# A change to a kernel

A Trainium2 kernel in raw Bass. Each change is traced through the code before it is run; then its result is given, and at the end why.

## The inputs

From the reference program:

~~~python
D_MODEL = 1024
BATCH = 1
SEQ = 256
DEPTH = 1
N_HEADS = 8
HEAD_DIM = 128
ATTN_WIDTH = N_HEADS * HEAD_DIM
ROPE_THETA = 10000.0
IDX_HEADS = 8
IDX_DIM = 64
IDX_TOPK_MAX = 256
Q_BLOCK = 32
SGU_GROUPS = 8
SGU_WIDTH = 1024
SGU_GROUP_DIM = SGU_WIDTH // SGU_GROUPS
CHUNK = 128
N_GROUPS = 4
EXPERTS_PER_GROUP = 8
N_EXPERTS = N_GROUPS * EXPERTS_PER_GROUP
TOP_K_INNER = 2
D_EXPERT = 256
NORM_EPS = 1e-6
SPLIT_SIZES = (ATTN_WIDTH, ATTN_WIDTH, ATTN_WIDTH,
               IDX_HEADS * IDX_DIM, IDX_DIM, IDX_HEADS,
               SGU_WIDTH, SGU_WIDTH,
               D_MODEL, D_MODEL)
D_IN_PROJ = sum(SPLIT_SIZES)
HEAD_DIM_2 = 64
A_HEADS = 4
B_HEADS = 4
C_HEADS = 8
C_KV_HEADS = 2
A_W = A_HEADS * HEAD_DIM_2
B_W = B_HEADS * HEAD_DIM_2
C_QW = C_HEADS * HEAD_DIM_2
C_KVW = C_KV_HEADS * HEAD_DIM_2
N_BRANCH = 3
IN_SIZES = (A_W, A_W, A_W, B_W, B_W, B_W, B_HEADS, C_QW, C_KVW, C_KVW, D_MODEL, D_MODEL, D_MODEL)
IN_COLS = sum(IN_SIZES)
MOBA_BLOCK = 256
def setup_inputs(seed=0):
    out = dict(first_inputs(seed))
    for name, value in second_inputs(seed + 1).items():
        if name != "x":
            out[name + "_2"] = value
    return out
def setup_inputs(seed=0):
    import zlib
    import numpy as np
    out = dict(_drawn_inputs(seed))
    spreads = {}
    factors = {'sgu_norm_g': 2.796,
     'b_router_group': 4.862,
     'b_router_expert': 3.831,
     'ln1_2': 2.712,
     'sinks_2': 5.041,
     'conv_b_2': 3.824,
     'ln2_2': 3.273}
    for name, (base, spread) in spreads.items():
        noise = np.random.default_rng([zlib.crc32(name.encode()), seed]).standard_normal(out[name].shape)
        drawn = base * np.exp(spread * noise) if base else spread * noise
        out[name] = __import__('jax').numpy.asarray(drawn.astype(out[name].dtype))
    for name, factor in factors.items():
        out[name] = (out[name] * factor).astype(out[name].dtype)
    return out
~~~

## The kernel

This version passes the check below. Parts that the changes do not touch are left out, as marked.

~~~python
import numpy as np
import concourse.bass as bass
from concourse import mybir
from contextlib import ExitStack
P = 128
S = 256
NT = S // P
D = 1024
KT = D // P
HEADS = 8
IDX_HEADS = 8
IDX_DIM = 64
# ... lines 13 to 15 left out
EXPERTS = 32
FE = 256
BANK = 512
UNIT = 512
STAGES = 2
QUAD = 4
TOPK_ROUNDS = SELECT // 8
POOL_SPLITS = (("pc", 0),)
CAP = P // QUAD
QUADS = EXPERTS // QUAD
# ... lines 26 to 29 left out
WIDTH = {"kiwi": P, "vvf": 388, "qbkc": 384}
# ... lines 31 to 38 left out
VA0, QB0, FB0, QC0, KC0, VC0, GATE0 = 512, 768, 1536, 1540, 2052, 2180, 2308
C_G1, C_SGU, C_LN1, C_LN2, C_CONVB, C_TAP0, C_TAP1, C_TAP2 = 0, 8, 16, 24, 32, 76, 120, 164
# ... lines 41 to 67 left out
    def unit(name, i, fills, dmas=1):
# ... lines 69 to 155 left out
    units_one = len(units)
    for half in range(2):
        steps.append({"op": "split", "unit": units_one, "half": half})
    for half in range(2):
# ... lines 160 to 239 left out
        after = next(n for n, s in enumerate(steps) if (s.get("kind"), s.get("i")) == behind)
# ... lines 241 to 251 left out
    for half in range(2):
# ... lines 253 to 256 left out
    counts, where = {"pj": 0, "at": 0}, {}
# ... lines 258 to 275 left out
def two_blocks(nc, a, out):
# ... lines 277 to 280 left out
    units, units_one, steps, counts, where = schedule()
    ctx = ExitStack()
    with ctx:
# ... lines 284 to 287 left out
        r32 = mybir.dt.float32r
# ... lines 289 to 292 left out
        def at_kib(name, kib, shape, dt=fp32):
            return nc.alloc_sbuf_tensor_at(name, shape, dt, offset=base + int(kib * KIB))
# ... lines 295 to 304 left out
        x_hi = at_kib("x_hi", 104, [P, KT, S], r32)
        x_lo = at_kib("x_lo", 112, [P, KT, S], r32)
# ... lines 307 to 331 left out
        wide_g = at_kib("wide_g", 0, [P, D])
# ... lines 333 to 362 left out
        forget = [v_tok[:, 0, 640:D], v_tok[:, 1, 640:D], qk[:, 13 * S:13 * S + 384], qk[:, 13 * S + 384:16 * S]]
# ... lines 364 to 366 left out
        vec = at_kib("vec", 204, [P, 216])
        small = at_kib("small", 204.875, [P, 288])
        r_row = at_kib("r_row", 206, [P, S])
        w_forget = at_kib("w_forget", 207.125, [P, KT, HEADS_B])
# ... lines 371 to 379 stand in the diff
            return small[:, used[0] - n:used[0]]
        iota32 = cell(CAP)
# ... lines 382 to 390 left out
        npass_i = cell(1).bitcast(i32)
# ... lines 392 to 406 left out
        spread = qk[:, 512:768]
        xg = [qk[:, c:c + D].rearrange("p (k c) -> p k c", k=KT) for c in (768, 2560)]
        silu_g, act_tok = qk[:, 1792:2048], qk[:, 2048:2304]
        act_feat = qk[:, 2304:2560].rearrange("p (f c) -> p f c", f=2)
        y_slots = [qk[:, c:c + D] for c in (768, 2560)]
# ... lines 412 to 415 left out
        ps = ctx.enter_context(nc.psum_tensor("ps", [P, 8, BANK], fp32))
# ... lines 417 to 419 left out
        first_in, first_hi = [sem("first_in0"), sem("first_in1")], sem("first_hi")
        scat0, left_scat, rstd2_ready = sem("scat0"), sem("left_scat"), sem("rstd2_ready")
# ... lines 422 to 432 left out
        bias_out, bias_in, normf_in, lnf_in, out_done = sem("bias_out"), sem("bias_in"), sem("normf_in"), sem("lnf_in"), sem("out_done")
        pj_full, at_full = sem("pj_full"), sem("at_full")
# ... lines 435 to 440 left out
        xf_act, xf_dve = sem("xf_act"), sem("xf_dve")
# ... lines 442 to 454 left out
        up_last_in, down_last_in = sem("up_last_in"), [sem("down_last_in0"), sem("down_last_in1")]
        pick_ready, gate_pick_ready = sem("pick_ready"), sem("gate_pick_ready")
        gather_a, gather_b, spread_full, spread_ready = sem("gather_a"), sem("gather_b"), sem("spread_full"), sem("spread_ready")
        xg_a, xg_b, up_a, up_full = sem("xg_a"), sem("xg_b"), sem("up_a"), sem("up_full")
        silu_ready, act_ready, act_tr, actf_ready = sem("silu_ready"), sem("act_ready"), sem("act_tr"), sem("actf_ready")
        down_a, down_b, y_a, y_b, scattered = sem("down_a"), sem("down_b"), sem("y_a"), sem("y_b"), sem("scattered")
# ... lines 461 to 478 left out
        def pj_wait_free(eng, n):
            if n >= 4:
                eng.wait_ge(pj_free[n % 4], n // 4)
# ... lines 482 to 495 left out
        def norm_bank(i, b):
            if i == 0:
                return (1, 2, 3, 5)[b]
            at = next(n for n, s in enumerate(steps) if s["op"] == "norm" and s["i"] == i)
            after = next(s for s in steps[at:] if s["op"] in ("pj", "ffn"))
            return (after.get("n", 0) + b) % 4
        def wait_split(eng, n, half=1):
            done = [s for s in steps if s["op"] == "split" and (s["unit"], s["half"]) <= (n, half)]
            pool = sum(s["pool"] for s in done)
            first = 2 if n > 0 else half + 1
            eng.wait_ge(lo_ready, first + len(done) - pool)
            if pool:
                eng.wait_ge(pool_lo_ready, pool)
# ... lines 509 to 518 left out
        def split_pair(n):
            if n < units_one:
                return w_hi[:, n % STAGES, :], w_lo[:, n % STAGES, :]
            return ff_pair(n % STAGES)
# ... lines 523 to 526 left out
        def staged3(n, cols=UNIT):
            return staged(n)[:, 0:KT * cols].rearrange("p (k c) -> p k c", c=cols)
        def parts(pair, cols=UNIT):
            return [w[:, 0:KT * UNIT // cols * cols].rearrange("p (k c) -> p k c", c=cols) for w in pair]
        def first_parts(half):
            ks, cols = slice(half * KT // 2, (half + 1) * KT // 2), WIDTH["vvf"]
            hi, lo = parts(split_pair(units_one), cols)
# ... lines 534 to 565 left out
        def expert_up(p, half, j, last=False):
# ... lines 567 to 577 left out
        def expert_down(p, j, last=False):
            if last:
                return down_last[j]
            if p == 0:
                return moe_down[:, j, :, :]
            return (down_odd_a if j < 2 else down_odd_b)[:, j % 2, :, :]
        def out2(h):
            kind, qt, _, half, _, _ = head2(h)
            return slice(half * HD2, half * HD2 + HD2), {"a": qt, "b": qt - 2, "c": qt - 4}[kind]
        @block.sync
        def _(eng):
            w_in = a["w_in"][0].rearrange("(k p) n -> p k n", p=P)
            w_in2 = a["w_in_2"][0].rearrange("(k p) n -> p k n", p=P)
            wa = a["w_branch_a"][0].rearrange("(k p) n -> p k n", p=P)
            wb = a["w_branch_b"][0].rearrange("(k p) n -> p k n", p=P)
# ... lines 593 to 598 stand in the diff
                if name == "kiwi":
                    eng.dma_start(staged3(n, P), w_in[:, :, KI0:KI0 + P]).then_inc(full, 16)
                elif name in first:
                    c = first[name] + i * UNIT
                    eng.dma_start(staged3(n), w_in[:, :, c:c + UNIT]).then_inc(full, 16)
                elif name in ("wa", "wb", "wo", "wo2"):
# ... lines 605 to 615 stand in the diff
                    eng.dma_start(dst[:, :, 256:384], w_in2[:, :, KC0:KC0 + 128]).then_inc(full, 16)
                elif name == "qka":
                    for half in range(2):
                        ks = slice(half * KT // 2, (half + 1) * KT // 2)
                        eng.dma_start(staged3(n)[:, ks, :], w_in2[:, ks, 0:UNIT]).then_inc((second_in, full)[half], 16)
                elif name == "kbvb":
                    eng.dma_start(staged3(n), w_in2[:, :, 1024:1024 + UNIT]).then_inc(full, 16)
                elif name == "qc":
                    dst = staged(n).rearrange("p (k i j c) -> p k i j c", k=KT, j=2, c=HD2)
                    src = w_in2[:, :, QC0:QC0 + UNIT].rearrange("p k (j i c) -> p k j i c", j=2, c=HD2)
                    for j in range(2):
                        for k in range(KT):
                            eng.dma_start(dst[:, k, :, j, :], src[:, k, j, :, :]).then_inc(full, 16)
                elif name == "g2":
                    c = GATE0 + i * UNIT
                    eng.dma_start(staged3(n), w_in2[:, :, c:c + UNIT]).then_inc(full, 16)
                elif name == "pab":
                    dst = staged(n).rearrange("p (k c) -> p k c", c=D)
                    eng.dma_start(dst[:, 0:2, :], a["w_pa_2"][0].rearrange("(k p) n -> p k n", p=P)).then_inc(full, 16)
                    eng.dma_start(dst[:, 2:4, :], a["w_pb_2"][0].rearrange("(k p) n -> p k n", p=P)).then_inc(full, 16)
                elif name == "pc":
                    dst = staged(n).rearrange("p (k c) -> p k c", c=D)
# ... lines 638 to 666 left out
            w_down = a["w_expert_out"][0].rearrange("e (p f) n -> p e f n", p=P)
            low, high = range(0, 2), range(2, 4)
# ... lines 669 to 686 left out
            def load_rest(it0):
                def next_quad(i, p):
                    eng.wait_ge(up_a, i * 2 + 1 + p + it0)
                    load_up(i * 2 + 2 + p, p, 0)
                    eng.wait_ge(up_full, i * 2 + 1 + p + it0)
# ... lines 692 to 694 left out
                    eng.wait_ge(down_b, i * 2 + 1 + p + it0)
                with eng.Fori(0, QUADS // 2 - 2) as i:
# ... lines 697 to 699 left out
                next_quad(QUADS // 2 - 2, 0)
                load_down(QUADS - 2, 0)
                eng.wait_ge(up_a, QUADS - 2 + it0)
                load_up(QUADS - 2, 0, 1, last=True)
                eng.wait_ge(up_full, QUADS - 2 + it0)
                load_up(QUADS - 1, 1, 0, last=True)
# ... lines 706 to 716 stand in the diff
                if n >= STAGES:
                    wait_split(eng, n - STAGES)
# ... lines 719 to 721 left out
                if (units[n]["name"], units[n]["i"]) == ("v", 1):
                    eng.dma_start(w_forget[:, :, :], w_in2[:, :, FB0:FB0 + HEADS_B]).then_inc(forget_in, 16)
                if (units[n]["name"], units[n]["i"]) == ("ga", 0):
                    eng.wait_ge(rope_parts, 11)
                    eng.wait_ge(at_full, where["score", IDX_HEADS - 1] + 1)
                    load_down(1, 1, range(1, 2))
                if (units[n]["name"], units[n]["i"]) == ("wb", 1):
                    eng.wait_ge(at_full, where["av", HEADS - 1] + 1)
# ... lines 730 to 736 left out
            for half in range(2):
                wait_split(eng, units_one - 2, half)
# ... lines 739 to 741 left out
            for half in range(2):
                wait_split(eng, units_one - 1, half)
                load_up(0, 0, 0, range(2 + half, 3 + half))
            eng.wait_ge(pj_full, units[units_one - 2]["read"])
            load_up(0, 0, 1, low)
            load_down(0, 0, low)
            eng.wait_ge(wo_read, 1)
            load_down(0, 0, high)
            eng.wait_ge(wo_read, 2)
            load_down(1, 1, range(3, 4))
            eng.wait_ge(pj_full, units[units_one - 1]["read"])
            load_up(0, 0, 1, high)
            load_down(1, 1, range(2, 3))
            load_rest(0)
            eng.wait_ge(npass_ready, 1)
# ... lines 757 to 762 stand in the diff
                    eng.wait_ge(down_b, r * QUADS - 1)
                    load_down(0, 0)
                    eng.wait_ge(down_b, r * QUADS)
                    load_up(1, 1, 0)
# ... lines 767 to 773 stand in the diff
                    eng.wait_ge(bias_out, 16)
# ... lines 775 to 784 stand in the diff
                load(n)
            w_up2 = a["w_up_2"][0].rearrange("(k p) (b n) -> b p k n", p=P, b=2)
            w_down2 = a["w_down_2"][0].rearrange("(f p) n -> p f n", p=P)
            def load_ff_up(u, p):
# ... lines 789 to 791 left out
                cols = slice(u * 256, u * 256 + 256) if static else bass.ds(u * 256, 256)
                for b in range(2):
                    dst = ff_stage(p).rearrange("p (k b c) -> p k b c", k=KT, b=2)[:, :, b, :]
                    eng.dma_start(dst, w_up2[b][:, :, cols]).then_inc(ff_up_in[p], 16)
# ... lines 796 to 802 left out
            eng.wait_ge(at_full, where["mt", 3] + 1)
# ... lines 804 to 810 left out
            eng.dma_start(wide_g2, a["ln_f_2"].unsqueeze(0).broadcast_to([P, D])).then_inc(lnf_in, 16)
# ... lines 812 to 824 left out
        def _(eng):
            mm = eng.matmul
            eng.wait_ge(consts_ready, 3)
            def three(out, still, moving, first, last):
# ... lines 829 to 834 stand in the diff
                    coming.pop(0)[1]()
            def by_features(bank, c0, w, c, x=(x_hi, x_lo), f0=0, k0=0, kt=KT):
# ... lines 837 to 841 left out
            def by_tokens(bank, c0, n, t, w, c, x=(x_hi, x_lo), ks=range(KT)):
                for k in ks:
# ... lines 844 to 846 left out
                return last
            def by_rows(bank, w, f, ks):
# ... lines 849 to 855 stand in the diff
            def keys_by_features(bank, w):
                for half in range(2):
                    coming.pop(0)
                for k in range(KT):
                    if k % (KT // 2) == 0:
                        wait_split(eng, 0, k // (KT // 2))
                    eng.wait_ge(xf_act, k + 1)
                    mm(ps[:, bank, 0:S], w[0][:, k, 0:P], x_hi[:, k, :], start=k == 0, stop=False)
                    mm(ps[:, bank, 0:S], w[1][:, k, 0:P], x_hi[:, k, :], start=False, stop=False)
                for k in range(KT):
                    eng.wait_ge(xf_dve, k + 1)
                    last = mm(ps[:, bank, 0:S], w[0][:, k, 0:P], x_lo[:, k, :], start=False, stop=k == KT - 1)
                return last
            def high_parts_first(bank, unit, w):
                for half in range(2):
                    coming.pop(0)
                    eng.wait_ge(hi_ready, hi_count(unit, half))
                    for m in range(2):
                        for k in range(half * KT // 2, (half + 1) * KT // 2):
                            for x in (x_hi, x_lo):
                                mm(ps[:, bank, m * S:(m + 1) * S], w[0][:, k, m * P:(m + 1) * P], x[:, k, :],
                                   start=(m, k) == (0, 0) and x is x_hi, stop=False, skip_group_check=True)
                for half in range(2):
                    wait_split(eng, unit, half)
                    for m in range(2):
                        for k in range(half * KT // 2, (half + 1) * KT // 2):
# ... lines 882 to 890 stand in the diff
                    wait_split(eng, s["unit"])
                elif s["first"] and kind != "qka":
                    for half in range(2):
                        coming.append((half * KT // 2, (lambda half=half: eng.wait_ge(first_hi, half + 1)) if kind == "vvf"
# ... lines 895 to 939 left out
                elif kind in ("wo", "wo2") and i == 0:
                    ahead = 4 if kind == "wo" else 6
                    by_tokens(bank, 0, BANK, 0, w, 0, ks=range(0, ahead))
                    for inner in steps:
                        if inner.get("inside") == (kind, 0):
                            fill_at(inner)
                    last = by_tokens(bank, 0, BANK, 0, w, 0, ks=range(ahead, KT))
# ... lines 947 to 970 stand in the diff
                elif kind == "kbvb":
                    if i == 1:
# ... lines 973 to 986 left out
                last.then_inc(pj_full, 1)
# ... lines 988 to 1133 left out
            def open_banks(t):
                for b in (2 * t, 2 * t + 1):
                    eng.wait_ge(at_free[b], (where["lg", 0] - b) // 4 + 1)
                    mm(ps[:, 4 + b, :], ident[:, :].bitcast(bf16)[:, 0:P], tri[:, :].bitcast(bf16), start=True, stop=True,
                       skip_group_check=True).then_inc(bank_open, 1)
            def route():
                def gather_of(half, t):
                    for kk in range(4):
                        k = 4 * half + kk
                        last = mm(ps[:, half, kk * P:(kk + 1) * P], xs_tok[:, t, k * P:(k + 1) * P],
                                  pick[:, t, :, :].rearrange("p e c -> p (e c)"), start=(t == 0 and kk == 0), stop=(t == 1),
                                  skip_group_check=True)
# ... lines 1146 to 1167 left out
                mm(ps[:, 2, 0:32], tri[:, 0:P], chosen[:, 1, :], start=False, stop=True).then_inc(rank_full, 1)
                for t in range(NT):
                    last = mm(ps[:, 3, 0:32], tri[:, P:S], chosen[:, t, :], start=(t == 0), stop=(t == 1))
                last.then_inc(rank_full, 1)
                eng.wait_ge(pick_ready, 1)
# ... lines 1173 to 1181 stand in the diff
                        eng.wait_ge(xs_ready, t + 1)
                    src = h_tok if i == 2 else xs_tok
                    for k in ks:
                        bank, c = norm_bank(i, k // 2), (k % 2) * S + t * P
                        fills = sum(1 for s in steps[:steps.index(cur)] if s["op"] == "pj" and s["n"] % 4 == bank)
                        if t == 0 and k % 2 == 0 and fills:
                            eng.wait_ge(pj_free[bank], fills)
# ... lines 1189 to 1195 stand in the diff
                eng.wait_ge(y_a, freed)
                eng.wait_ge(y_b, freed)
                for half in range(2):
                    for kk in range(4):
                        k = 4 * half + kk
                        for t in range(NT):
# ... lines 1202 to 1207 stand in the diff
                eng.wait_ge(act_ready, it + 1)
                for half in range(2):
                    if half == 1:
                        if not final:
                            gather(it + 1, it + 1)
                        eng.wait_ge(gate_pick_ready, it + 1)
                        eng.wait_ge(actf_ready, it + 1)
# ... lines 1215 to 1217 left out
                        last.then_inc(spread_full, 1)
                    eng.wait_ge((xg_a, xg_b)[half], it + 1)
                    if half == 0 and not final:
                        eng.wait_ge(moe_in[(0, 4)[p]], it * 32 + (64, 32)[p])
                    elif half == 0:
                        eng.wait_ge(moe_in[1], (r + 1) * (48 * (QUADS - 2) + 64))
# ... lines 1224 to 1227 left out
                    else:
                        eng.wait_ge(moe_in[1], r * (48 * (QUADS - 2) + 64) + (q - p) * 48 + (64, 96)[p])
                        if p == 1:
                            eng.wait_ge(more_in, r * (16 * (QUADS - 2)) + (q - p) * 16 + 32)
                    for kk in range(4):
                        k = 4 * half + kk
                        for j in range(QUAD):
                            last = mm(ps[CAP * j:CAP * (j + 1), 2, :], xg[p][:, k, CAP * j:CAP * (j + 1)],
                                      expert_up(p, half, j, tail)[:, kk, :], start=(k == 0), stop=(k == KT - 1),
                                      skip_group_check=True)
                    last.then_inc((up_a, up_full)[half], 1)
                eng.wait_ge(act_ready, it + 2)
# ... lines 1240 to 1242 left out
                eng.wait_ge(actf_ready, it + 2)
                if not final:
                    eng.wait_ge(xg_b, it + 2)
                if p == 0:
                    eng.wait_ge(moe_in[2], it * 32 + 64)
# ... lines 1248 to 1271 stand in the diff
                eng.wait_ge(spread_ready, it + 1)
                for t in range(NT):
                    for half in range(2):
                        if t == 0:
                            eng.wait_ge((y_a, y_b)[half], it + 2)
                        last = scatter(t, half)
                    last.then_inc((scat0, scattered)[t], 1)
            def moe():
                for primed in (y_a, y_b, act_ready, actf_ready, spread_full, scattered):
                    eng.sem_inc(primed, 1)
                def quads(r, count):
                    with eng.Fori(0, QUADS // 2 - 1) as i:
                        for p in range(2):
                            quad(r, i * 2 + p, p)
                    eng.wait_ge(npass_ready, 1)
                    eng.reg_load(count, npass_i[0:1, 0:1])
                    quad(r, QUADS - 2, 0, True)
                    quad(r, QUADS - 1, 1, True)
                eng.wait_ge(residual_in, 4)
                count = eng.alloc_register("passes")
# ... lines 1292 to 1297 stand in the diff
                for primed in (ff_conv, ff_down):
                    eng.sem_inc(primed, 1)
# ... lines 1300 to 1303 left out
                def first_up():
                    w = parts(ff_pair(1))
                    eng.wait_ge(ff_lo, 1)
                    wait_read(eng, "at", "ft", 1)
                    for half in range(2):
# ... lines 1309 to 1312 left out
                        for n, m in enumerate((2, 3, 0, 1)):
# ... lines 1314 to 1316 left out
                            for k in range(half * KT // 2, (half + 1) * KT // 2):
                                for b, f in ((0, 0), (0, 1), (1, 0)):
                                    last = mm(ps[:, bank, c0:c0 + S], w[b][:, k, m * P:(m + 1) * P], (f_hi, f_lo)[f][:, k, :],
                                              start=(m % 2, k, b, f) == (0, 0, 0, 0), stop=(k, b) == (KT - 1, 1),
                                              skip_group_check=True)
# ... lines 1322 to 1332 left out
                def down(u, p):
                    eng.wait_ge(ffd_lo, u + 1)
                    eng.wait_ge(ff_act_lo, u + 1)
                    pair = ff_down_pair(u)
                    order = [(m, t, hf) for m in range(2) for t in range(NT) for hf in range(2)]
                    if isinstance(u, int) and u == FFN_UNITS - 1:
                        order = [(m, t, hf) for t in range(NT) for hf in range(2) for m in range(2)]
                    for m, t, hf in order:
                        still = [x[:, p, m, t * P:(t + 1) * P] for x in (act_hi, act_lo)]
                        c = m * D + hf * BANK
                        moving = [x[:, c:c + BANK] for x in pair]
                        for b, f in ((0, 0), (0, 1), (1, 0)):
                            last = mm(ps[:, last_sum(t, hf), :], still[b], moving[f], start=False, stop=False,
                                      skip_group_check=True)
                        if isinstance(u, int) and u == FFN_UNITS - 1 and m == 1:
                            last.then_inc(last_bank, 1)
                    if not isinstance(u, int) or u < FFN_UNITS - 1:
                        last.then_inc(ff_down, 1)
# ... lines 1351 to 1379 left out
        def _(eng):
# ... lines 1381 to 1396 left out
            def norm(i):
                if i == 0:
                    for t in range(NT):
                        squares_of(i, t)
                g0 = (C_G1, None, C_LN1, C_LN2)[i]
                if i == 0:
                    split(0, 0)
# ... lines 1404 to 1413 stand in the diff
                if n == units_one + 1:
                    eng.wait_ge(*((second_in, 16), (loaded[u["stage"]], u["loaded"]))[half])
                if half == 0:
                    if n != units_one + 1:
                        eng.wait_ge(loaded[u["stage"]], u["loaded"])
                    if n >= STAGES:
                        eng.wait_ge(pj_full, units[n - STAGES]["read"])
                cols = slice(half * u["size"] // 2, (half + 1) * u["size"] // 2)
                act(split_pair(n)[0][:, cols], staged(n)[:, cols], ACT.Copy).then_inc(hi_ready, 1)
            def split_first(half):
                eng.wait_ge(first_in[half], 16 * 2)
                if half == 0:
                    eng.wait_ge(forget_in, 16)
                for hi, _, src in first_parts(half):
                    last = act(hi, src, ACT.Copy)
                last.then_inc(first_hi, 1)
            def split_tiles(hi, src, f):
                act(hi[:, f:f + 2, :], src[:, f:f + 2, :], ACT.Copy).then_inc(act_split, 1)
            def evac_pj(s):
# ... lines 1433 to 1452 left out
                elif kind == "g2":
                    dst = (su_tok, sv_tok, ga_tok)[i // 4]
# ... lines 1455 to 1570 left out
            def moe():
# ... lines 1572 to 1586 left out
                passes = eng.value_load(npass_i[0:1, 0:1], min_val=1, max_val=S // CAP)
# ... lines 1588 to 1595 left out
            def ff_split_up(u, p, halves=range(2)):
# ... lines 1597 to 1601 left out
                for half in halves:
                    cols = slice(half * KT * UNIT // 2, (half + 1) * KT * UNIT // 2)
# ... lines 1604 to 1651 left out
            for s in steps:
                if s["op"] == "split":
                    if s["unit"] not in (units_one, units_one + 1):
                        split(s["unit"], s["half"])
                    elif s["unit"] == units_one and s["half"] == 0:
                        split_first(0)
# ... lines 1658 to 1662 left out
                    else:
                        ff_split_up(1, 1)
# ... lines 1665 to 1671 stand in the diff
                elif s["op"] == "trig":
                    trig()
# ... lines 1674 to 1693 left out
        def _(eng):
            tt, ts, stt = eng.tensor_tensor, eng.tensor_scalar, eng.scalar_tensor_tensor
# ... lines 1696 to 1716 left out
            def norm(i):
                if i != 2:
                    for t in range(0 if i == 0 else 1, NT):
                        norm_tile(i, t)
                if i == 3:
                    return
                g0 = (C_G1, None, C_LN1, C_LN2)[i]
                if i == 0:
# ... lines 1725 to 1738 stand in the diff
                if n == units_one:
                    eng.wait_ge(first_hi, half + 1)
                else:
                    eng.wait_ge(hi_ready, hi_count(n, half))
                if n == units_one:
                    for hi, lo, src in first_parts(half):
                        last = tt(lo, src, hi.bitcast(fp32), ALU.subtract)
                    last.then_inc(lo_ready, 1)
                    return
                hi, lo = split_pair(n)
                tt(lo[:, cols], staged(n)[:, cols], hi[:, cols].bitcast(fp32), ALU.subtract).then_inc(lo_ready, 1)
            splits = [0]
            def split_tiles(lo, src, hi, f):
                splits[0] += 1
                eng.wait_ge(act_split, splits[0])
                tt(lo[:, f:f + 2, :], src[:, f:f + 2, :], hi[:, f:f + 2, :].bitcast(fp32), ALU.subtract).then_inc(dve_split, 1)
            def ff_split_up(u, p, halves=range(2)):
                for half in halves:
                    eng.wait_ge(ff_hi, u * 2 + half + 1)
                    cols = slice(half * KT * UNIT // 2, (half + 1) * KT * UNIT // 2)
                    hi, lo = ff_pair(1 - p)
# ... lines 1760 to 2083 left out
            def sgunorm():
# ... lines 2085 to 2100 left out
                for t in range(NT):
                    ts(sv_tok[:, t, :], sv_tok[:, t, :], mv[:, t, 0:1], rstd[:, t:t + 1], ALU.subtract, ALU.mult).then_inc(sgu_normed, 1)
            def moe():
                def gathered(it, q, p):
                    eng.wait_ge(gate_pick_ready, it)
                    for t in range(NT):
                        last = pick_slots(t, q)
# ... lines 2108 to 2118 stand in the diff
                            gathered(it0 + i * 2 + p + 1, i * 2 + p + 1, 1 - p)
# ... lines 2120 to 2144 stand in the diff
                    hi, lo = ff_down_pair(u)
                    tt(lo, ff_down_stage(p), hi.bitcast(fp32), ALU.subtract).then_inc(ffd_lo, 1)
                def unit(u, p):
                    eng.wait_ge(ff_up, u + 1)
                    for b in range(2):
                        wide = ps[:, 2 * p + b, :].rearrange("p (m t) -> p m t", m=2)
                        tt(wide, wide, r_row[:, :].unsqueeze(1).broadcast_to([P, 2, S]), ALU.mult).then_inc(ff_scaled, 1)
# ... lines 2152 to 2172 left out
                    tt(flat(act_lo), silu_ff[:, p, :], flat(act_hi).bitcast(fp32), ALU.subtract).then_inc(ff_act_lo, 1)
# ... lines 2174 to 2179 left out
                    unit(i * 2, 0)
                    unit(i * 2 + 1, 1)
                unit(FFN_UNITS - 3, 0)
                unit(FFN_UNITS - 2, 1)
                unit(FFN_UNITS - 1, 0)
                eng.wait_ge(lnf_in, 16)
                for b in range(4):
                    eng.wait_ge(last_squares, b + 1)
                    cols = slice(b % 2 * BANK, (b % 2 + 1) * BANK)
                    tt(h_tok[:, b // 2, cols], ps[:, last_sum(b // 2, b % 2), :], wide_g2[:, cols], ALU.mult).then_inc(scaled, 1)
                    if b % 2 == 1:
                        last_norm(b // 2)
            def between_norm():
# ... lines 2193 to 2197 left out
                step(ts(ms, ms, 1.0 / D, EPS, ALU.mult, ALU.add))
# ... lines 2199 to 2395 left out
~~~

## The check

Each version is built for the chip and then run in the instruction-level simulator with its race detector on. The run must end, and the outputs must be finite and agree with the reference within bounds. A version can fail by a data race, a semaphore race, a deadlock, NaN or inf, wrong values, a read of memory that it has not written, or a refusal by the build. The simulator fills memory that was never written with NaN and refuses most reads of bytes that still belong to an earlier tile.

## Change 1, to the kernel above

~~~diff
--- before.py
+++ after.py
@@ -371,9 +371,11 @@
         first_stage = at_kib("first_stage", 80, [P, KT * UNIT])
         stage2 = at_kib("stage2", 32, [P, STAGES, KT * UNIT])
         w_odd = at_kib("w_odd", 0, [P, STAGES, KT * UNIT], r32)
-        raw_hi = at_kib("raw_hi", 144, [P, KT, S], r32)
-        raw_lo = at_kib("raw_lo", 152, [P, KT, S], r32)
+        raw_hi = [at_kib(f"raw_hi{n}", kib, [P, KT // 2, S], r32) for n, kib in enumerate((176, 144))]
+        raw_lo = [at_kib(f"raw_lo{n}", kib, [P, KT // 2, S], r32) for n, kib in enumerate((180, 148))]
         used = [0]
+        def raw(x, k):
+            return x[k // (KT // 2)][:, k % (KT // 2), :]
         def cell(n):
             used[0] += n
             assert used[0] <= 288
@@ -593,6 +595,11 @@
             wo = a["w_out"][0].rearrange("(k p) n -> p k n", p=P)
             wo2 = a["w_o_2"][0].rearrange("(k p) n -> p k n", p=P)
             first = {"qi": QI0, "q": Q0, "k": K0, "v": V0, "su": SU0, "sv": SV0, "ga": GA0, "gb": GB0}
+            def load_first(half):
+                dst = staged3(units_one, WIDTH["vvf"])
+                ks = slice(half * KT // 2, (half + 1) * KT // 2)
+                eng.dma_start(dst[:, ks, 0:256], w_in2[:, ks, VA0:VA0 + 256]).then_inc(first_in[half], 16)
+                eng.dma_start(dst[:, ks, 256:384], w_in2[:, ks, VC0:VC0 + 128]).then_inc(first_in[half], 16)
             def load(n):
                 u = units[n]
                 name, i, full = u["name"], u["i"], loaded[u["stage"]]
@@ -605,11 +612,7 @@
                     w = {"wa": wa, "wb": wb, "wo": wo, "wo2": wo2}[name]
                     eng.dma_start(staged3(n), w[:, :, i * UNIT:(i + 1) * UNIT]).then_inc(full, 16)
                 elif name == "vvf":
-                    dst = staged3(n, WIDTH[name])
-                    for half in range(2):
-                        ks = slice(half * KT // 2, (half + 1) * KT // 2)
-                        eng.dma_start(dst[:, ks, 0:256], w_in2[:, ks, VA0:VA0 + 256]).then_inc(first_in[half], 16)
-                        eng.dma_start(dst[:, ks, 256:384], w_in2[:, ks, VC0:VC0 + 128]).then_inc(first_in[half], 16)
+                    load_first(1)
                 elif name == "qbkc":
                     dst = staged3(n, WIDTH[name])
                     eng.dma_start(dst[:, :, 0:256], w_in2[:, :, QB0:QB0 + 256]).then_inc(full, 16)
@@ -706,11 +709,15 @@
                 eng.wait_ge(down_b, QUADS - 2 + it0)
                 load_up(QUADS - 1, 1, 1, last=True)
                 eng.wait_ge(up_full, QUADS - 1 + it0)
-                for half in range(2):
-                    for j in range(QUAD):
-                        cols = slice(half * BANK, (half + 1) * BANK)
-                        e = QUADS * QUAD - QUAD + j
-                        eng.dma_start(expert_down(1, j, True)[:, :, cols], w_down[:, e, :, cols]).then_inc(down_last_in[half], 16)
+                load_last(0)
+            def load_last(half):
+                for j in range(QUAD):
+                    cols = slice(half * BANK, (half + 1) * BANK)
+                    e = QUADS * QUAD - QUAD + j
+                    eng.dma_start(expert_down(1, j, True)[:, :, cols], w_down[:, e, :, cols]).then_inc(down_last_in[half], 16)
+            def load_gain(half):
+                cols = slice(half * BANK, (half + 1) * BANK)
+                eng.dma_start(wide_g[:, cols], a["norm_f_g"][cols].unsqueeze(0).broadcast_to([P, BANK])).then_inc(normf_in, 16)
             for n in range(units_one):
                 if n == STAGES:
                     row_loads()
@@ -757,6 +764,7 @@
             passes = eng.value_load(npass_i[0:1, 0:1], min_val=1, max_val=S // CAP)
             with eng.If(passes > 1):
                 with eng.Fori(1, passes) as r:
+                    load_last(1)
                     eng.wait_ge(up_a, r * QUADS)
                     load_up(0, 0, 0)
                     load_up(0, 0, 1)
@@ -767,7 +775,11 @@
                     load_down(1, 1)
                     load_up(1, 1, 1, low)
                     load_rest(r * QUADS)
-            eng.dma_start(wide_g[:, :], a["norm_f_g"].unsqueeze(0).broadcast_to([P, D])).then_inc(normf_in, 16)
+            load_gain(0)
+            eng.wait_ge(down_b, passes * QUADS - 1)
+            load_first(0)
+            load_last(1)
+            load_gain(1)
             for n in range(units_one, len(units)):
                 if n == units_one + STAGES + 1:
                     eng.wait_ge(down_b, passes * QUADS)
@@ -775,10 +787,7 @@
                     for p in range(0, P, COPIES):
                         skewed = bass.AP(bias_rows.tensor, P - 1 - p, [[SKEW - 1, COPIES], [COPIES * SKEW, 12], [1, S]])
                         eng.dma_start(bias2[p:p + COPIES], skewed).then_inc(bias_in, 16)
-                if n == units_one:
-                    eng.wait_ge(y_b, passes * QUADS)
-                    eng.wait_ge(up_full, passes * QUADS)
-                elif n == units_one + 1:
+                if n == units_one + 1:
                     eng.wait_ge(up_a, passes * QUADS)
                 elif n > units_one + STAGES:
                     wait_split(eng, n - STAGES)
@@ -829,6 +838,8 @@
                 mm(out, still[0], moving[0], start=first, stop=False)
                 mm(out, still[0], moving[1], start=False, stop=False)
                 return mm(out, still[1], moving[0], start=False, stop=last)
+            raw_bank = [(where["vvf", t]) % 4 for t in range(NT)]
+            raw_pair = parts(split_pair(units_one), WIDTH["vvf"])
             coming = []
             def wait_coming(k):
                 while coming and coming[0][0] <= k:
@@ -849,7 +860,7 @@
                 for m in range(2):
                     for k in ks:
                         for b, x in ((0, raw_hi), (0, raw_lo), (1, raw_hi)):
-                            last = mm(ps[:, bank, m * S:(m + 1) * S], w[b][:, k, (2 * f + m) * P:(2 * f + m + 1) * P], x[:, k, :],
+                            last = mm(ps[:, bank, m * S:(m + 1) * S], w[b][:, k, (2 * f + m) * P:(2 * f + m + 1) * P], raw(x, k),
                                       start=(m, k, b) == (0, 0, 0) and x is raw_hi, stop=(k, b) == (KT - 1, 1),
                                       skip_group_check=True)
                 return last
@@ -882,9 +893,7 @@
                             last = mm(ps[:, bank, m * S:(m + 1) * S], w[1][:, k, m * P:(m + 1) * P], x_hi[:, k, :],
                                       start=False, stop=k == KT - 1, skip_group_check=True)
                 return last
-            first_tile = 0
             def fill_pj(s):
-                nonlocal first_tile
                 n, kind, i = s["n"], s["kind"], s["i"]
                 bank = n % 4
                 if s["first"] and kind in ("pab", "pc"):
@@ -947,24 +956,22 @@
                 elif kind in ("wo", "wo2"):
                     last = by_tokens(bank, 0, BANK, i % 2, w, 0)
                 elif kind == "vvf":
+                    low, high = range(KT // 2), range(KT // 2, KT)
                     if i == 0:
-                        first_tile = bank
+                        pj_wait_free(eng, n + 1)
+                        passes = eng.value_load(npass_i[0:1, 0:1], min_val=1, max_val=S // CAP)
+                        raw_by_high(0, 0, low)
+                        last_down(passes)
+                        raw_by_high(0, 1, low[0:2])
+                        last_scatter(passes)
+                        raw_by_high(0, 1, low[2:4])
+                        raw_by_low(0, 0)
+                        norm(2, 1)
                         return
-                    for half in range(2):
-                        ks = range(half * KT // 2, (half + 1) * KT // 2)
-                        for t, b in enumerate((first_tile, bank)):
-                            for k in ks:
-                                wait_coming(k)
-                                for x in (raw_hi, raw_lo):
-                                    mm(ps[:, b, 0:388], x[:, k, t * P:(t + 1) * P], w[0][:, k, 0:388],
-                                       start=k == 0 and x is raw_hi, stop=False)
-                        wait_split(eng, s["unit"], half)
-                        for t, b in enumerate((first_tile, bank)):
-                            for k in ks:
-                                last = mm(ps[:, b, 0:388], raw_hi[:, k, t * P:(t + 1) * P], w[1][:, k, 0:388],
-                                          start=False, stop=k == KT - 1)
-                            if (t, half) == (0, 1):
-                                last.then_inc(pj_full, 1)
+                    for t in range(NT):
+                        raw_by_high(1, t, high)
+                    raw_by_low(1, 0).then_inc(pj_full, 1)
+                    last = raw_by_low(1, 1)
                 elif kind == "qbkc":
                     for m in range(2 if i == 0 else 1):
                         last = by_features(bank, m * S, w, (2 * i + m) * P)
@@ -1173,9 +1180,9 @@
                 eng.wait_ge(routed_xs, 2)
                 for half in range(2):
                     gather_of(half, 1).then_inc((gather_a, gather_b)[half], 1)
-            def norm(i):
-                halves = [range(0, KT // 2), range(KT // 2, KT)] if i == 2 else [range(KT)]
-                for t, ks in [(t, ks) for ks in halves for t in range(NT)]:
+            def norm(i, half=0):
+                ks = range(half * KT // 2, (half + 1) * KT // 2) if i == 2 else range(KT)
+                for t in range(NT):
                     if i == 2:
                         eng.wait_ge(scaled, 2 * (ks.start // (KT // 2)) + t + 1)
                     else:
@@ -1189,7 +1196,9 @@
                         last = eng.transpose(ps[:, bank, c:c + P], src[:, t, k * P:(k + 1) * P], ident[:, :])
                         if t == NT - 1 and k % 2 == 1:
                             last.then_inc(norm_tr, 1)
-                for k in range(KT if i != 0 else 0):
+                    if (i, half, t) == (2, 1, 1):
+                        raw_by_low(0, 1)
+                for k in ks if i != 0 else ():
                     coming.append((k, lambda k=k: eng.wait_ge(xf_dve, KT * (0, None, 1, 2)[i] + max(k, 1) + 1)))
             def gather(it, freed):
                 eng.wait_ge(pick_ready, it + 1)
@@ -1202,6 +1211,36 @@
                             last = mm(ps[:, half, kk * P:(kk + 1) * P], xs_tok[:, t, k * P:(k + 1) * P],
                                       pick[:, t, :, :].rearrange("p e c -> p (e c)"), start=(t == 0), stop=(t == 1))
                     last.then_inc((gather_a, gather_b)[half], 1)
+            def down_half(p, half, final):
+                for f in range(2):
+                    for j in range(QUAD):
+                        last = mm(ps[CAP * j:CAP * (j + 1), half, :], act_feat[:, f, CAP * j:CAP * (j + 1)],
+                                  expert_down(p, j, final)[:, f, half * BANK:(half + 1) * BANK], start=(f == 0), stop=(f == 1),
+                                  skip_group_check=True)
+                last.then_inc((down_a, down_b)[half], 1)
+            def scatter_half(p, t, half):
+                return mm(ps[:, 4 + 2 * t + half, :], spread[:, t * P:(t + 1) * P],
+                          y_slots[p][:, half * BANK:(half + 1) * BANK], start=False, stop=False,
+                          skip_group_check=True)
+            def last_down(passes):
+                eng.wait_ge(down_last_in[1], passes * 64)
+                down_half(1, 1, True)
+            def last_scatter(passes):
+                eng.wait_ge(y_b, passes * QUADS + 1)
+                for t in range(NT):
+                    scatter_half(1, t, 1).then_inc((scat0, scattered)[t], 1)
+            def raw_by_high(half, t, ks):
+                for k in ks:
+                    wait_coming(k)
+                    for x in (raw_hi, raw_lo):
+                        mm(ps[:, raw_bank[t], 0:388], raw(x, k)[:, t * P:(t + 1) * P], raw_pair[0][:, k, 0:388],
+                           start=k == 0 and x is raw_hi, stop=False)
+            def raw_by_low(half, t):
+                wait_split(eng, units_one, half)
+                for k in range(half * KT // 2, (half + 1) * KT // 2):
+                    last = mm(ps[:, raw_bank[t], 0:388], raw(raw_hi, k)[:, t * P:(t + 1) * P], raw_pair[1][:, k, 0:388],
+                              start=False, stop=k == KT - 1)
+                return last
             def quad(r, q, p, tail=False):
                 it = r * QUADS + q
                 final = tail and p == 1
@@ -1248,24 +1287,16 @@
                 elif not final:
                     eng.wait_ge(moe_in[3], r * (32 * (QUADS - 2)) + q * 32 + 32)
                 def down(half):
-                    for f in range(2):
-                        for j in range(QUAD):
-                            last = mm(ps[CAP * j:CAP * (j + 1), half, :], act_feat[:, f, CAP * j:CAP * (j + 1)],
-                                      expert_down(p, j, final)[:, f, half * BANK:(half + 1) * BANK], start=(f == 0), stop=(f == 1),
-                                      skip_group_check=True)
-                    last.then_inc((down_a, down_b)[half], 1)
+                    down_half(p, half, final)
                 def scatter(t, half):
-                    return mm(ps[:, 4 + 2 * t + half, :], spread[:, t * P:(t + 1) * P],
-                              y_slots[p][:, half * BANK:(half + 1) * BANK], start=False, stop=False,
-                              skip_group_check=True)
+                    return scatter_half(p, t, half)
                 if final:
                     eng.wait_ge(spread_ready, it + 1)
-                    for half in range(2):
-                        eng.wait_ge(down_last_in[half], r * 64 + 64)
-                        down(half)
-                        eng.wait_ge((y_a, y_b)[half], it + 2)
-                        for t in range(NT):
-                            scatter(t, half).then_inc((scat0, scattered)[t] if half == 1 else left_scat, 1)
+                    eng.wait_ge(down_last_in[0], r * 64 + 64)
+                    down(0)
+                    eng.wait_ge(y_a, it + 2)
+                    for t in range(NT):
+                        scatter(t, 0).then_inc(left_scat, 1)
                     return
                 for half in range(2):
                     down(half)
@@ -1292,6 +1323,8 @@
                 eng.reg_mov(count, 1)
                 with eng.Fori(0, count) as r:
                     with eng.If(r > 0):
+                        last_down(r)
+                        last_scatter(r)
                         gather(r * QUADS, r * QUADS + 1)
                     quads(r, count)
             def ffn():
@@ -1404,10 +1437,12 @@
                     split(0, 1)
                     eng.wait_ge(vec_ready, 1)
                 for b in range(4):
+                    if (i, b) == (2, 2):
+                        split_first(1)
                     eng.wait_ge(norm_tr, 4 * (0, None, 1, 2)[i] + b + 1)
                     for m in range(2):
                         k = 2 * b + m
-                        act((raw_hi if i == 2 else x_hi)[:, k, :], ps[:, norm_bank(i, b), m * S:(m + 1) * S], ACT.Copy,
+                        act(raw(raw_hi, k) if i == 2 else x_hi[:, k, :], ps[:, norm_bank(i, b), m * S:(m + 1) * S], ACT.Copy,
                             scale=vec[:, g0 + k:g0 + k + 1]).then_inc(xf_act, 1)
             def split(n, half):
                 u = units[n]
@@ -1665,7 +1700,6 @@
                 elif s["op"] == "norm" and s["i"] != 3:
                     norm(s["i"])
                     if s["i"] == 2:
-                        split_first(1)
                         split(units_one + 1, 0)
                         split(units_one + 1, 1)
                         between(0)
@@ -1725,14 +1759,21 @@
                     first_vector()
                     split(0, 0)
                     split(0, 1)
+                if i == 2:
+                    raw_low_parts(1)
+                    split(units_one, 1)
+                    return
                 for k in range(KT):
                     if k % 2 == 0:
                         eng.wait_ge(xf_act, KT * (0, None, 1, 2)[i] + k + 2)
-                    hi, lo = (raw_hi, raw_lo) if i == 2 else (x_hi, x_lo)
-                    stt(lo[:, k, :], ps[:, norm_bank(i, k // 2), (k % 2) * S:(k % 2 + 1) * S], vec[:, g0 + k:g0 + k + 1],
-                        hi[:, k, :].bitcast(fp32), ALU.mult, ALU.subtract).then_inc(xf_dve, 1)
-                if i == 2:
-                    split(units_one, 1)
+                    stt(x_lo[:, k, :], ps[:, norm_bank(i, k // 2), (k % 2) * S:(k % 2 + 1) * S], vec[:, g0 + k:g0 + k + 1],
+                        x_hi[:, k, :].bitcast(fp32), ALU.mult, ALU.subtract).then_inc(xf_dve, 1)
+            def raw_low_parts(half):
+                for k in range(half * KT // 2, (half + 1) * KT // 2):
+                    if k % 2 == 0:
+                        eng.wait_ge(xf_act, KT + k + 2)
+                    stt(raw(raw_lo, k), ps[:, norm_bank(2, k // 2), (k % 2) * S:(k % 2 + 1) * S], vec[:, C_LN1 + k:C_LN1 + k + 1],
+                        raw(raw_hi, k).bitcast(fp32), ALU.mult, ALU.subtract).then_inc(xf_dve, 1)
             def split(n, half):
                 u = units[n]
                 cols = slice(half * u["size"] // 2, (half + 1) * u["size"] // 2)
@@ -2108,11 +2149,14 @@
                     last.then_inc(pick_ready, 1)
                     copy_gathered(it, p)
                     pick_gates(it, q)
-                def products(it, p):
+                def second_half(done, p):
+                    eng.wait_ge(down_b, done)
+                    eng.tensor_copy(y_slots[p][:, BANK:2 * BANK], ps[:, 1, :]).then_inc(y_b, 1)
+                def products(it, p, last=False):
                     eng.wait_ge(silu_ready, it + 1)
                     tt(act_tok, silu_g, ps[:, 2, S:2 * S], ALU.mult).then_inc(act_ready, 1)
-                    eng.wait_ge(down_b, it + 1)
-                    eng.tensor_copy(y_slots[p][:, BANK:2 * BANK], ps[:, 1, :]).then_inc(y_b, 1)
+                    if not last:
+                        second_half(it + 1, p)
                 def quads(it0):
                     with eng.Fori(0, QUADS // 2 - 1) as i:
                         for p in range(2):
@@ -2120,25 +2164,29 @@
                             products(it0 + i * 2 + p, p)
                     gathered(it0 + QUADS - 1, QUADS - 1, 1)
                     products(it0 + QUADS - 2, 0)
-                    products(it0 + QUADS - 1, 1)
+                    products(it0 + QUADS - 1, 1, True)
                 quads(0)
                 passes = eng.value_load(npass_i[0:1, 0:1], min_val=1, max_val=S // CAP)
                 with eng.If(passes > 1):
                     with eng.Fori(1, passes) as r:
+                        second_half(r * QUADS, 1)
                         flat = rank.rearrange("p t e -> p (t e)")
                         ts(flat, flat, float(CAP), None, ALU.subtract).then_inc(pos_updated, 1)
                         eng.wait_ge(pos_updated, r)
                         gathered(r * QUADS, 0, 0)
                         quads(r * QUADS)
-                eng.wait_ge(normf_in, 16)
                 for hf in range(2):
                     half = slice(hf * BANK, (hf + 1) * BANK)
-                    eng.wait_ge(*((left_scat, passes * NT), (scat0, passes * QUADS))[hf])
+                    if hf == 1:
+                        second_half(passes * QUADS, 1)
+                    eng.wait_ge(normf_in, 16 * (hf + 1))
+                    eng.wait_ge(*((left_scat, passes * NT - 1), (scat0, passes * QUADS))[hf])
                     tt(h_tok[:, 0, half], ps[:, 4 + hf, :], wide_g[:, half], ALU.mult).then_inc(scaled, 1)
-                    if hf == 1:
-                        eng.wait_ge(scattered, passes * QUADS + 1)
+                    eng.wait_ge(*((left_scat, passes * NT), (scattered, passes * QUADS + 1))[hf])
                     eng.wait_ge(scaled, 2 * hf + 1)
                     tt(h_tok[:, 1, half], ps[:, 6 + hf, :], wide_g[:, half], ALU.mult).then_inc(scaled, 1)
+                    if hf == 0:
+                        raw_low_parts(0)
             def ffn():
                 def split_down(u, p):
                     eng.wait_ge(ffd_hi, u + 1)
~~~

### Trace

1. The diff, in order.
- `raw_hi`/`raw_lo` become lists: low features at 176 and 180 KiB, high features at 144 and 148 KiB, 4 KiB each.
- `load_first(half)` issues two DMAs per `first_in[half]`; `load` keeps only half 1.
- `load_last(half)` splits the final down weights; `load_rest` issues half 0. `load_gain(half)` splits the `wide_g` load, both halves on `normf_in`.
- The later-pass loop gains `load_last(1)`. After it come gain 0, a `down_b` wait, first 0, last 1 and gain 1.
- The waits on `y_b` and `up_full` before `units_one` go.
- PE moves the final right down and scatter into the `vvf` fill. `norm(2)` is called by half.
- ACT moves `split_first(1)` inside its norm. DVE moves `raw_low_parts(0)` and `second_half` around the left scaling.

2. Does the later right half deadlock the passes? With one pass, PE finishes quad 7's left half and increments `left_scat` twice. Sync waits `down_b >= 7`, supplied by quads 0 to 6, so it can issue `load_first(0)` and `load_last(1)`. PE later waits `down_last_in[1] >= 64`, four DMAs of 16. DVE reaches `second_half(8, 1)` after the left scaling and the low parts. `last_down` makes `down_b` 8, DVE makes `y_b` 1+8=9, and `last_scatter` waits exactly 9. These counts close.

3. For two passes, iteration r=1 has sync issue `load_last(1)` (64). PE executes `last_down(1)` and `last_scatter(1)`, with waits of 64 and 9, before the new gather. DVE starts with `second_half(8, 1)`. After the second pass the tail DMA makes 128 and the tail waits are 128 and 17. The priming adds only one to `y_b`. No trip loses an increment. The new right destination load is later than before, after `up_full >= 7`, so that move does not expose its own destination earlier.

4. Can the left scaling start? DVE waits `left_scat >= NT*passes-1`, then `NT*passes`. Two PE matmuls produce these in order: 1 then 2 for one pass, 3 then 4 for two. `scaled` becomes 1 and 2, what PE `norm(2,0)` needs. ACT writes four high parts; `raw_low_parts(0)` waits `xf_act` 10 and 12 and gives `xf_dve` four more. PE's raw matmuls can then proceed. The right scaling gives `scaled` 3 and 4 for `norm(2,1)`. This chain closes too.

5. Do raw banks get overwritten too soon? `raw_bank[0]` is norm bank b=0, and `raw_bank[1]` is b=1, if `where` counts consecutively as its use with `n % 4` indicates. At k=0 the `coming` entry waits `xf_dve` KT+2, after both features in bank b=0. By k=3 it waits KT+4, after both in b=1. The DVE reads follow the ACT copies. `down_half` writes physical bank 1; its relation to b=0..3 depends on `where`, whose constructor is left out. The bank numbers cannot be fixed here.

6. Is the initial high weight wait lost? `coming` holds norm entries and a `first_hi` entry for each half; their final arrangement after append is in omitted lines. The unchanged front-popping consumer gives no reason to infer a new missing wait. For half 1, the remaining `first_hi` entry at 4 comes ahead of the new norm entries 4 to 7, so raw k=4 waits for both. That part closes.

7. Who protects the stage at 80 KiB? Formerly unit `units_one` waited `y_b >= passes*8` and `up_full >= passes*8`; now half 0 and half 1 follow only `down_b >= passes*8-1`. That value proves quad 6's down is done, but not quad 7's up. A `vvf` half takes 4*388*4 = 6208 bytes per partition. Unit `units_one + 2` also inherited the removed waits, although it follows the `up_a` wait. The layout of the final up buffers is left out, so an overlap stays open. The same limit applies to the new low raw buffers at 176 to 184 KiB.

8. Which increments meet the new gain waits? Sync does `load_gain(0)`, then waits `down_b >= passes*8-1`, issues other DMAs, and does `load_gain(1)`. Both DMAs end in `.then_inc(normf_in, 16)`. DVE waits `normf_in >= 16` before reading columns 0 to 511 and 32 before the others. Is gain 0 complete before gain 1 is issued? The intervening `down_b` wait observes PE work, not this DMA. Nothing on sync waits for `normf_in`.

9. Can DVE consume the first 16 before gain 1 is issued? Its left scaling waits for quad 7's left scatter. Sync needs only quad 6's final down to go on. So DVE's `>= 16` can be pending while both gain DMAs are in flight. The Trainium skill's DMA page says that each increment of 16 is assembled from engine completions and that two DMAs sharing one semaphore can fill an intermediate count together, before the first has landed. For example, twelve completions from gain 0 and four from gain 1 make 16 with part of the left gain missing. Same-queue issue does not close it. The old single DMA had one total of 16; here different increments can meet the first threshold.

10. Is the other split using the same pattern? `first_in` and `down_last_in` have separate semaphores for their halves. `normf_in` does not. Its `>= 32` wait is a full total; only its `>= 16` wait is ambiguous.

11. The counted PE, DVE and ACT chains finish. Possible overlap from the removed waits remains unresolved by the printed layout. The finding supported in full is the shared `normf_in` with a partial wait, so the forecast is a semaphore race, with a data race on the reused stage as the second possibility.

Verdict before the run: it fails with a semaphore race (chance of passing: 27 in 100).

### Result

The version failed with a semaphore race.

~~~text
SemaphoreRace: DVE (I-8373) waits for semaphore $144 normf_in >= 16, which can be met by SP (I-676) (incremented it to 16) and also by SP (I-689) (incremented it to 32): on hardware the wait may pass after either.
~~~

## Trying a fix

Step 9 found it: DVE (I-8373) waits `normf_in >= 16`, SP (I-676), gain 0, raises it to 16 and SP (I-689), gain 1, to 32. No further semaphore can be allocated, so here gain 1 is issued after gain 0's full 16.

~~~diff
--- before.py
+++ after.py
@@ -780,4 +780,5 @@
             load_first(0)
             load_last(1)
+            eng.wait_ge(normf_in, 16)
             load_gain(1)
             for n in range(units_one, len(units)):
~~~

Gain 1 is now issued only after gain 0's own 16 increments have arrived, so its increments come after those that DVE's `>= 16` counts, and `>= 32` stays a full total. Sync's new wait depends only on a DMA already issued, so it adds no cycle and no semaphore. The remaining risk is a fault hidden behind this one: step 7's open overlap at 80 KiB or at 176 to 184 KiB. Chance of passing: 78 in 100.

The patched version ran through, but was refused by a rule of the check.

~~~text
negative_wait: it waits on a semaphore against a negative constant, or a register that may be negative, for which a chip waits for ever: leave such a wait out: ['DVE_tmp_7140', 'SP_tmp_680']
~~~

### A second try, on top of the first

The first fault is gone and the run went through; a rule it hid now shows. The message names one SP and one DVE temporary that may be negative. The likely pair are change 1's `passes * QUADS - 1` on `down_b` and `passes * NT - 1` on `left_scat`, the only printed wait counts that take one from `passes`. With `passes` at least 1 they are 7 and 1 or more, so the rule likely ignores `min_val`. Both need counts without a subtraction. `y_b` is primed with 1 and raised once per quad, by `second_half` after its `down_b` wait. At `passes * QUADS` it has quad 6's copy, which follows `down_b >= passes * QUADS - 1` and precedes the left scaling. For `left_scat`, `passes * NT` covers both tiles.

~~~diff
--- before.py
+++ after.py
@@ -777,5 +777,5 @@
                     load_rest(r * QUADS)
             load_gain(0)
-            eng.wait_ge(down_b, passes * QUADS - 1)
+            eng.wait_ge(y_b, passes * QUADS)
             load_first(0)
             load_last(1)
@@ -2182,5 +2182,5 @@
                         second_half(passes * QUADS, 1)
                     eng.wait_ge(normf_in, 16 * (hf + 1))
-                    eng.wait_ge(*((left_scat, passes * NT - 1), (scat0, passes * QUADS))[hf])
+                    eng.wait_ge(*((left_scat, passes * NT), (scat0, passes * QUADS))[hf])
                     tt(h_tok[:, 0, half], ps[:, 4 + hf, :], wide_g[:, half], ALU.mult).then_inc(scaled, 1)
                     eng.wait_ge(*((left_scat, passes * NT), (scattered, passes * QUADS + 1))[hf])
~~~

Both new counts are products of `passes` with no subtraction, and both stood in the kernel before the change. Each orders at least what the old one did. DVE reaches quad 6's `second_half` without sync's later loads, and PE issues both left scatters before `last_down`, so no cycle forms. The remaining risk is that the two temporaries belong to other, unprinted waits. Chance of passing: 90 in 100.

The patched version passed the check.

The run confirms the order on `normf_in` and that no other wait breaks the rule; the patched version was not run on a chip. The patch cures the race. It gives up some overlap: gain 1 waits for gain 0 to land, `load_first(0)` and `load_last(1)` wait for quad 6's copy, and tile 0's left scaling waits for both left scatters. No run tested the last two alone, and no printed line shows the first try's "No further semaphore can be allocated".

## Why change 1 failed

The deciding rule comes from the check's message, and the Trainium skill's DMA page supports it: a wait for 16 stands for one landed DMA only when no other DMA can add to the semaphore before that DMA's own 16 have arrived. A later increment is safe once it is ordered after the wait or after the increments that the wait counts. A chip could otherwise scale with unfilled parts of left `wide_g`; that harm is not run. Before the change one gain DMA gave one total of 16.

The second rule comes from the check too: it refuses a wait against a count that may be negative, since a wait against a negative count waits for ever on a chip. Before the change, the `y_b` and `left_scat` waits used products of `passes` with nothing subtracted. With `passes` at least 1 the change's own counts stay positive, so the refusal concerns what the check can prove of the register, and no run showed a wait that hangs. As to this rule the second try only quiets the check, with waits that order more than the change asked for; the race was cured by the first try's wait. That `passes` is at least 1 rests on `min_val=1`, since the lines that compute `npass_i` are left out.

The trace in hindsight. Steps 8 and 9 decided it: no sync wait on `normf_in` between the DMAs, and a threshold of 16 that mixed completions can reach. The steps count `down_b` and `left_scat` correctly for one and two passes, but do not ask whether a count with one subtracted can be proved non-negative.

Step 5 rests on `where`, step 6 on the left-out handling of `coming`, and step 7 on left-out buffer placement. Step 7's doubt, `down_b` at 7 without quad 7's up, was not reported. The first try kept that wait and ran through before the rule refused it. The patched version waits, with one pass, for `y_b` at 8, which with the priming of 1 is seven right-half copies, through quad 6, so it does not prove quad 7's up done either. Both runs speak against such an overlap in the simulator and settle nothing about a chip.

To carry over. When one DMA is split into two and its consumer gets an intermediate threshold, check whether both DMAs increment the same semaphore and whether anything holds the second until the first has completed or that wait has passed.
